# A change to a kernel

A Trainium2 kernel in raw Bass. Each change is traced through the code before it is run; then its result is given, and at the end why.

## The inputs

From the reference program:

~~~python
D_MODEL = 1024
BATCH = 1
SEQ = 256
DEPTH = 4
CHUNK = 64
N_MIXERS = 3
EPS = 1e-6
DSA_HEADS = 16
DSA_HEAD_DIM = D_MODEL // DSA_HEADS
IDX_HEADS = 8
IDX_DIM = 64
TOPK_MAX = 256
Q_BLOCK = CHUNK
DSA_IN = 3 * D_MODEL + IDX_HEADS * IDX_DIM + IDX_DIM + IDX_HEADS
NEG_INF = -1e30
RWKV_HEAD = 64
RWKV_HEADS = D_MODEL // RWKV_HEAD
LORA_DECAY = 64
LORA_A = 64
LORA_GATE = 128
GN_EPS = 64e-5
S5_GROUP = 16
S5_GROUPS = D_MODEL // S5_GROUP
S5_STATE = 64
DT_MIN = 1e-3
DT_MAX = 1e-1
D_FF = 2816
CONV_W = 3
N_A = (DEPTH + 2) // 3
N_B = (DEPTH + 1) // 3
N_C = DEPTH // 3
kernel_name = 'hybrid_dsa_rwkv7_s5_convffn'
~~~

The reference program's inputs, by name, type and shape:

~~~text
x: float32 [1, 256, 1024]
norm_mix: float32 [4, 1024]
norm_ffn: float32 [4, 1024]
dsa_w_in: float32 [2, 1024, 3656]
dsa_q_norm: float32 [2, 64]
dsa_k_norm: float32 [2, 64]
dsa_kidx_norm: float32 [2, 64]
dsa_w_out: float32 [2, 1024, 1024]
rwkv_mu: float32 [1, 6, 1024]
rwkv_w_rkv: float32 [1, 3, 1024, 1024]
rwkv_w0: float32 [1, 1024]
rwkv_w1: float32 [1, 1024, 64]
rwkv_w2: float32 [1, 64, 1024]
rwkv_a0: float32 [1, 1024]
rwkv_a1: float32 [1, 1024, 64]
rwkv_a2: float32 [1, 64, 1024]
rwkv_g1: float32 [1, 1024, 128]
rwkv_g2: float32 [1, 128, 1024]
rwkv_k_k: float32 [1, 1024]
rwkv_k_a: float32 [1, 1024]
rwkv_r_k: float32 [1, 16, 64]
rwkv_ln_g: float32 [1, 1024]
rwkv_ln_b: float32 [1, 1024]
rwkv_w_out: float32 [1, 1024, 1024]
s5_a_re: float32 [1, 64, 64]
s5_a_im: float32 [1, 64, 64]
s5_log_step: float32 [1, 64]
s5_b_re: float32 [1, 64, 64, 16]
s5_b_im: float32 [1, 64, 64, 16]
s5_c_re: float32 [1, 64, 16, 64]
s5_c_im: float32 [1, 64, 16, 64]
s5_d: float32 [1, 1024]
s5_w_glu: float32 [1, 1024, 2048]
s5_b_glu: float32 [1, 2048]
ffn_w_up: float32 [4, 1024, 5632]
ffn_conv_w: float32 [4, 3, 5632]
ffn_conv_b: float32 [4, 5632]
ffn_w_down: float32 [4, 2816, 1024]
~~~

## The kernel

This version passes the check below. Parts that the changes do not touch are left out, as marked.

~~~python
from contextlib import ExitStack
import numpy as np
import concourse.bass as bass
from concourse import mybir
ALU = mybir.AluOpType
ACT = mybir.ActivationFunctionType
AX_X = mybir.AxisListType.X
F32 = mybir.dt.float32
F32R = mybir.dt.float32r
P = 128
D = 1024
T = 256
DEPTH = 4
DC = D // P
# ... lines 15 to 22 left out
F = 2816
FC = F // P
MASKED = -1e30
TAKEN = -3e38
TILE = 256
SLOT = DC * TILE
NSLOT = 3
# ... lines 30 to 35 stand in the diff
NCH = T // CH
NLEV = 5
UNITS = 4
S5_L = 8
S5_N = T // S5_L
S5_G = 64
S5_C = 16
# ... lines 43 to 47 left out
for _name, _rows in (("norm_mix", DEPTH * DC), ("dsa_q_norm", 2), ("dsa_k_norm", 2), ("dsa_kidx_norm", 2),
# ... lines 49 to 51 left out
                     ("s5_b_glu", 2 * DC), ("ffn_conv_w", DEPTH * 3 * 2 * FC), ("ffn_conv_b", DEPTH * 2 * FC)):
# ... lines 53 to 68 left out
        self.sem, self.n = sem, 0
# ... lines 70 to 73 left out
class Plan:
    def __init__(self):
        self.tiles = []
        self.tile = {}
        self.used = {}
        self.split = {}
        self.split_tiles = []
        self.half = {}
        self.slot_dmas = [0] * NSLOT
        self.fills = [0] * NBANK
        self.bank = {}
    def weights(self, key, dmas=1, split=False):
# ... lines 86 to 92 stand in the diff
        self.slot_dmas[slot] += 16 * dmas
        self.tiles.append(key)
        self.tile[key] = (n, slot, self.slot_dmas[slot])
    def fill(self, key, bank):
        self.fills[bank] += 1
        self.bank[key] = (bank, self.fills[bank])
def make_plan(layers):
    plan = Plan()
    def simple(keys, dmas=1, split=False, nbank=NBANK):
        for i, key in enumerate(keys):
            plan.weights(key, dmas, split)
            plan.fill(key, plan.next % nbank)
            plan.next += 1
            plan.used[key] = ("bank_full", plan.bank[key])
    plan.next = 0
    for L in layers:
        kind = L % 3
        plan.next = 0
        if kind == 0:
            simple([(L, "i", i) for i in range(2)], split=True, nbank=DSA_BANKS)
            plan.weights((L, "s", 0))
            plan.fill((L, "s", 0), DSA_BANKS)
            plan.used[(L, "s", 0)] = ("bank_full", plan.bank[(L, "s", 0)])
            simple([(L, s, i) for s in "kqvo" for i in range(4)], split=True, nbank=DSA_BANKS)
        elif kind == 1:
            for s, i in RWKV_TILES:
                plan.weights((L, s, i), 3 if s in ("lora1", "lora2") else 1)
            for s, i, bank in RWKV_FILLS:
                plan.fill((L, s, i), bank)
            for s, i in RWKV_TILES:
                plan.used[(L, s, i)] = ("bank_full", plan.bank[(L, "g", 3) if s == "lora2" else (L, s, i)])
            for i, bank in enumerate(RWKV_OUT_BANKS):
                plan.weights((L, "o", i), split=True)
                plan.fill((L, "o", i), bank)
                plan.used[(L, "o", i)] = ("bank_full", plan.bank[(L, "o", i)])
# ... lines 128 to 134 stand in the diff
            for b in range(2):
                plan.fill((L, "down", m, b), DOWN_BANKS[m] + b)
            for g in range(3):
                plan.used[(L, "down", m, g)] = (("down_part", L), 2 * m + g + 1) if g < 2 else \
                    ("bank_full", plan.bank[(L, "down", m, 1)])
    return plan
def trunk(nc, A, out, layers=(0, 1, 2, 3)):
    plan = make_plan(layers)
    ctx = ExitStack()
    with ctx:
        sems = {}
        def sem(*name):
            if name not in sems:
                sems[name] = ctx.enter_context(nc.semaphore("_".join(str(x) for x in name)))
            return sems[name]
# ... lines 150 to 159 left out
        rstd = sb("rstd", T)
# ... lines 161 to 169 left out
        c_difference = sb("c_difference", S5_H, S5_C)
        eps = sb("eps", 3)
        area_at = -(-nc.sbuf_base // 64) * 64
        def placed(name, slot, shape, dtype=F32R):
            return nc.alloc_sbuf_tensor_at(name, [P, *shape], dtype, offset=area_at + int(slot * 2048) * 4)
        work = placed("work", 0, [20, 2048], F32)
        w_high = [placed(f"w_high{i}", s, [2, DC, P]) for i, s in enumerate((17, 18))]
# ... lines 177 to 184 stand in the diff
        banks = [psum[:, i, :] for i in range(8)]
        def slot_view(s, a, b):
            return work[:, s, 0:a * b].rearrange("p (a b) -> p a b", a=a)
        def col(name, i=0, r=0):
            i += PAR[name][0]
            return par[:, i:i + 1] if isinstance(r, int) else par[:, bass.ds(r * ROUND + i, 1)]
        def bank_of(key):
            return banks[plan.bank[key][0]]
        def wait_full(eng, key, more=0):
# ... lines 194 to 207 stand in the diff
            earlier = [x for x in layers if x < L and (name in mlp_names or x % 3 == 0)]
            return per_layer[name] * len(earlier)
        def signal(name):
            return sem(name[0]), since(*name) if len(name) > 1 else 0
        vector_step, pool_step, scalar_step = Marks(sem("vector_step")), Marks(sem("pool_step")), Marks(sem("scalar_step"))
        hT = slot_view(16, DC, T)
        sq = [slot_view(8, DC, T), slot_view(13, DC, T)]
        def updates(L, ffn=0):
            return 4 * (1 + 2 * layers.index(L) + ffn)
        freed = {}
        for L in layers:
            if L % 3 == 0:
                for i in range(4):
                    freed[(L, "q", i)] = (("q_raw", L), i + 1)
                    freed[(L, "k", i)] = (("k_scaled", L), i + 3)
                    freed[(L, "v", i)] = (("v_ready", L), i + 1)
                for i in range(2):
                    freed[(L, "i", i)] = (("qi_ready", L), i + 1)
                freed[(L, "s", 0)] = (("k_scaled", L), 2)
            if L % 3 == 1:
                for i in range(4):
                    for n, s in enumerate("krv"):
                        freed[(L, s, i)] = (("rkv_ready", L), 4 * n + i + 1)
                    freed[(L, "w", i)] = (("wa_ready", L), 4 * i + 2)
                    freed[(L, "a", i)] = (("wa_ready", L), 4 * i + 4)
                    freed[(L, "g", i)] = (("g_ready", L), i + 1)
                freed[(L, "lora1", 0)] = (("lora_ready", L), 3)
            if L % 3 == 2:
                for m in range(4):
                    freed[(L, "glu", 2 * m)] = (("glu_ready", L), m + 1)
                    freed[(L, "glu", 2 * m + 1)] = (("glu_gate", L), 2 * m + 2)
            else:
# ... lines 240 to 247 stand in the diff
        by_fill = {v: k for k, v in plan.bank.items()}
        def wait_free(pe, key):
            b, n = plan.bank[key]
            if n > 1:
                name, value = freed[by_fill[(b, n - 1)]]
                done, offset = signal(name)
                pe.wait_ge(done, value + offset)
        PER_ROUND = ROUND // NSLOT * 16
        def landed(eng, key, r=0):
            _, slot, count = plan.tile[key]
            eng.wait_ge(sem("weights_in", slot), r * PER_ROUND + count)
            return ring[:, slot, :].rearrange("p (k n) -> p k n", n=TILE)
# ... lines 260 to 266 stand in the diff
        def by_rows(key):
            return key[1] in ("k", "v")
        def wait_half(eng, key, after, r=0):
# ... lines 270 to 276 stand in the diff
                wait_used(eng, key, r)
        def half_done(key, mm, last_of_first):
            if last_of_first and key in plan.half:
                mm.then_inc(sem("tile_half"), 1)
        def rows_of(key):
            return min(DC, FC - key[3] * DC) if key[1] == "down" else DC
# ... lines 283 to 289 left out
        def round_weights(act, key, *blocks, r=0):
            n = plan.split[key]
            w = landed(act, key, r)
            for b in blocks or range(2):
                if n >= NSPLIT and b:
                    wait_used(act, plan.split_tiles[n - NSPLIT], r)
                elif n >= NSPLIT:
                    wait_half(act, plan.split_tiles[n - NSPLIT], key, r)
                raw, high, _ = split_part(key, b, w)
                act.activation(high, raw, ACT.Copy).then_inc(sem("w_rounded", b), 1)
        def rest_of_weights(eng, key, b, r=0):
            n = plan.split[key]
            w = ring[:, plan.tile[key][1], :].rearrange("p (k n) -> p k n", n=TILE)
            raw, high, low = split_part(key, b, w)
            eng.wait_ge(sem("w_rounded", b), r * ROUND + n + 1)
            eng.tensor_tensor(low, raw, high.bitcast(F32), ALU.subtract).then_inc(sem("w_split", b), 1)
        def ahead(split, eng, key, *block, r=0):
            n = plan.split[key] + NSPLIT
            if n < len(plan.split_tiles) and (plan.split_tiles[n][0] == key[0] or plan.split_tiles[n][0] % 3 == 0):
                split(eng, plan.split_tiles[n], *block, r=r)
        def split_weights(pe, key, b, r=0):
            n = plan.split[key]
            pe.wait_ge(sem("w_split", b), r * ROUND + n + 1)
            return w_high[n % NSPLIT][:, b], w_low[n % NSPLIT][:, b]
        def product(pe, out_, lhs, rhs, start, stop):
            pe.matmul(out_, lhs[0], rhs[0], start=start, stop=False, skip_group_check=True)
            pe.matmul(out_, lhs[0], rhs[1], start=False, stop=False, skip_group_check=True)
            return pe.matmul(out_, lhs[1], rhs[0], start=False, stop=stop, skip_group_check=True)
# ... lines 318 to 341 left out
        def round_early(act, n, m):
# ... lines 343 to 345 left out
            for c in (2 * m, 2 * m + 1):
                act.activation(early_parts[n % 2][0][:, c, :], xT[:, c, :], ACT.Identity,
# ... lines 348 to 350 left out
        def split_early(dve, n, m):
            first = DC * h_splits(n)
            for c in (2 * m, 2 * m + 1):
                high, low = (x[:, c, :] for x in early_parts[n % 2])
                dve.wait_ge(sem("early_rounded"), first + c + 1)
                dve.scalar_tensor_tensor(out=low, in0=xT[:, c, :], scalar=gain_col(n, c), in1=high.bitcast(F32),
# ... lines 357 to 385 left out
        def idle_turns(pe, n, bank=6):
            for _ in range(n):
                pe.transpose(banks[bank][:, 0:P], ident[:, :], ident[:, :])
        def norm_root(act, n):
            act.wait_ge(sem("mean_square"), n + 1)
            act.activation(rstd[:, :], banks[7][:, 0:T], ACT.Sqrt, bias=eps[:, 0:1]).then_inc(sem("root"), 1)
        def norm_scale(dve, n, gain, L, then=lambda c: None, in_psum=None, low_last=False):
            inverse = rstd[:, :] if in_psum is None else in_psum
            if n == 0:
                dve.wait_ge(sem("mean_square"), 1)
            else:
                dve.wait_ge(sem("root"), n + 1)
                dve.wait_ge(vector_step.sem, vector_step.mark(dve.reciprocal(inverse, rstd[:, :])))
# ... lines 399 to 411 left out
        def rest_of_h(dve, n, c):
            dve.wait_ge(sem("h_rounded"), DC * h_splits(n) + c + 1)
            dve.tensor_tensor(x_low[:, c, :], hT[:, c, :], x_high[:, c, :].bitcast(F32),
# ... lines 415 to 419 left out
        def norm_round(act, n, key):
            for c in range(DC):
                wait_h(act, n, c)
                act.activation(x_high[:, c, :], hT[:, c, :], ACT.Copy).then_inc(sem("h_rounded"), 1)
                if c == 0:
                    ahead(round_weights, act, key)
        def norm_index(L, ffn):
            return 2 * layers.index(L) + ffn
        def wait_h(eng, n, c=DC - 1):
            eng.wait_ge(sem("h_ready"), DC * n + c + 1)
        def wait_split_h(pe, n, c=DC - 1):
            pe.wait_ge(sem("h_split"), DC * h_splits(n) + c + 1)
        def project(pe, key, x, ready=None, halfway=None):
            wait_free(pe, key)
            parts = {}
            for k, b in chunks_and_blocks(DC, ready):
# ... lines 436 to 439 left out
                if b not in parts:
                    parts[b] = split_weights(pe, key, b) if key in plan.split else landed(pe, key)
                out_, start, stop = bank_of(key)[:, b * T:(b + 1) * T], k == 0 and (b == 0 or not ready), k == DC - 1
                if key in plan.split:
                    mm = product(pe, out_, (parts[b][0][:, k, :], parts[b][1][:, k, :]), (x[0][:, k, :], x[1][:, k, :]),
                                 start, stop)
                    half_done(key, mm, b == 0 and k == DC - 1)
                else:
                    mm = pe.matmul(out_, parts[b][:, k, b * P:(b + 1) * P], x[:, k, :], start=start, stop=stop,
                                   skip_group_check=True)
            mm.then_inc(sem("bank_full", plan.bank[key][0]), 1)
# ... lines 451 to 454 left out
        def project_tokens(pe, key, x, halfway, ready=None):
            wait_free(pe, key)
            n = plan.split[key] % NSPLIT
            for b in range(TT):
# ... lines 459 to 461 left out
                for k in range(DC):
# ... lines 463 to 466 left out
                    mm = product(pe, bank_of(key)[:, b * TILE:(b + 1) * TILE], (x[0][:, k, tok], x[1][:, k, tok]),
                                 (w_high[n][:, :, k, :], w_low[n][:, :, k, :]), k == 0, k == DC - 1)
                    half_done(key, mm, b == TT - 1 and k == DC // 2 - 1)
            mm.then_inc(sem("bank_full", plan.bank[key][0]), 1)
        def add_residual(dve, L, s):
            for m in range(4):
                if m < 3:
                    ahead(rest_of_weights, dve, (L, s, m), 0)
                wait_full(dve, (L, s, m))
                pair = xT[:, 2 * m:2 * m + 2, :]
                dve.tensor_tensor(pair, pair, bank_of((L, s, m))[:, :].rearrange("p (a b) -> p a b", a=2),
# ... lines 478 to 481 left out
            ahead(rest_of_weights, dve, (L, s, 3), 0)
        def add_down(dve, L):
            for m in range(4):
                for g in range(3):
                    if (m, g) != (3, 2):
                        ahead(rest_of_weights, dve, (L, "down", m, g), 0)
                    if before_s5(L) and 3 * m + g < LAST_PART:
                        s5_tables(dve, 3 * m + g)
                sums = psum[:, DOWN_BANKS[m]:DOWN_BANKS[m] + 2, :]
                if m < 3:
                    for b in range(2):
                        wait_full(dve, (L, "down", m, b))
                    pair = xT[:, 2 * m:2 * m + 2, :]
                    vector_step.mark(dve.tensor_tensor(pair, pair, sums[:, :, T:2 * T], ALU.add))
                    dve.wait_ge(vector_step.sem, vector_step.n)
                    dve.tensor_tensor(pair, pair, sums[:, :, 0:T], ALU.add).then_inc(sem("x_ready"), 1)
                else:
# ... lines 499 to 501 left out
                    for b in range(2):
                        wait_full(dve, (L, "down", 3, b))
                        dve.tensor_tensor(xT[:, 6 + b, :], xT[:, 6 + b, :], sums[:, b, 0:T],
# ... lines 505 to 509 left out
            ahead(rest_of_weights, dve, (L, "down", 3, 2), 0)
        def wait_slot(sp, key, r=0):
            n = plan.tile[key][0] - NSLOT
            if n >= 0:
                old = plan.tiles[n]
                if old in plan.split:
                    for b in range(2):
                        sp.wait_ge(sem("w_split", b), r * ROUND + plan.split[old] + 1)
                else:
                    wait_used(sp, old)
        def send(sp, key, pieces, r=0):
# ... lines 521 to 545 left out
        UP_TILES = FC
        LOOPED = UP_TILES // ROUND - 1
        REST = ROUND * (LOOPED + 1)
        def send_mlp(sp, L):
            up, down = A["ffn_w_up"][L], A["ffn_w_down"][L]
            def up_tile(k, r=0):
                c0 = k % 2 * F + k // 2 * TILE
                send(sp, (L, "up", k), lambda dst: [(dst, rows(up, c0 + r * (ROUND // 2 * TILE)))], r)
            for k in range(ROUND):
                up_tile(k)
            with sp.Fori(0, LOOPED) as r:
                for k in range(ROUND, 2 * ROUND):
                    up_tile(k, r)
            for k in range(REST, UP_TILES):
                up_tile(k)
            for m in range(4):
                for g in range(3):
                    kn = rows_of((L, "down", m, g))
                    send(sp, (L, "down", m, g),
                         lambda dst: [(dst[:, 0:kn, :], rows(down, m * TILE, g * DC, kn))])
        conv = work[:, 9:11, :].rearrange("p a b -> p (a b)")[:, 0:3 * 1024].rearrange(
            "p (j h c t) -> p j h c t", j=3, h=2, c=2)
        gated = work[:, 10:12, :].rearrange("p a b -> p (a b)")[:, 1024:2560].rearrange(
            "p (j c t) -> p j c t", j=3, c=2)
        def over_up_tiles(eng, pair):
            for j in range(ROUND // 2):
                pair(j, 0)
            with eng.Fori(0, LOOPED) as r:
                for j in range(ROUND // 2, ROUND):
                    pair(j, r)
            for j in range(REST // 2, UP_TILES // 2):
                pair(j, 0)
        PJ = ROUND // 2
        def before_s5(L):
            return L + 1 in layers and (L + 1) % 3 == 2
        def before_dsa(L):
            return L + 1 in layers and (L + 1) % 3 == 0
        def mlp_pe(pe, L):
            n = norm_index(L, 1)
            early = early_parts[1]
            def pair(j, r):
# ... lines 587 to 611 stand in the diff
            for m in range(4):
                for g in range(3):
                    if m == 0:
                        pe.wait_ge(sem("inner_ready"), min(4 * (g + 1), FC // 2) + since("inner_ready", L))
                    kn = rows_of((L, "down", m, g))
                    for b in range(2):
                        key = (L, "down", m, b)
# ... lines 619 to 621 left out
                        high, low = split_weights(pe, (L, "down", m, g), b)
                        for k in range(kn):
                            c = g * DC + k
                            first, last = g == 0 and k == 0, g == 2 and k == kn - 1
                            if m < 3:
                                pe.matmul(banks[bank][:, :], high[:, k, :], inner[:, :, c, :], start=first, stop=False,
                                          skip_group_check=True)
                                mm = pe.matmul(banks[bank][:, 0:T], low[:, k, :], inner_high[:, c, :], start=False,
                                               stop=last, skip_group_check=True)
                            else:
                                mm = product(pe, banks[bank][:, 0:T], (high[:, k, :], low[:, k, :]),
                                             (inner_high[:, c, :], inner_low[:, c, :]), first, last)
                        half_done((L, "down", m, g), mm, b == 0)
                        if g == 2:
# ... lines 636 to 641 stand in the diff
                act.activation(inner_high[:, at(2 * j, r), :], gated[:, j % 3], ACT.Copy).then_inc(sem("inner_rounded"), 1)
            def pair(j, r):
                if j == 0:
                    ahead(round_weights, act, (L, "up", 1))
# ... lines 646 to 662 stand in the diff
                    round_inner(j - 1, r)
            over_up_tiles(act, pair)
            round_inner(UP_TILES // 2 - 1, 0)
            for m in range(4):
                for g in range(3):
                    if (m, g) != (3, 2):
                        ahead(round_weights, act, (L, "down", m, g))
                    if before_s5(L):
                        s5_exponentials(act, 3 * m + g)
                if before_dsa(L):
                    round_early(act, norm_index(L, 1) + 1, m)
            ahead(round_weights, act, (L, "down", 3, 2))
        def at(c, r, n=2):
            return slice(c, c + n) if isinstance(r, int) else bass.ds(r * ROUND + c, n)
        def mlp_pool(pool, L):
            def rest_of_inner(j, r):
# ... lines 679 to 692 stand in the diff
                    ahead(rest_of_weights, pool, (L, "down", m, g), 1)
                    if before_s5(L):
                        s5_angles(pool, 3 * m + g)
        def scale_bank(dve, key, done, out_=None):
            wait_full(dve, key)
            pair = bank_of(key)[:, :].rearrange("p (a b) -> p a b", a=2)
            dve.tensor_tensor(pair if out_ is None else out_, pair, rstd[:, :].unsqueeze(1).to_broadcast([P, 2, T]),
                              ALU.mult).then_inc(done, 1)
        def mlp_dve(dve, L):
            def pair(j, r):
                if before_s5(L) and j == UP_TILES // 2 - 1:
                    dve.wait_ge(sem("params_turned"), 1)
# ... lines 705 to 716 stand in the diff
                            lag = 2 - tap
                            if tap == 1:
                                dve.wait_ge(sem("tap2_done"), r * (4 * PJ) + (4 * j + 2 * h + 2 + since("tap2_done", L)))
                                done = sem("tap1_done")
                            else:
                                dve.wait_ge(sem("tap1_done"), r * (4 * PJ) + (4 * j + 2 * h + b + 1 + since("tap1_done", L)))
# ... lines 723 to 737 stand in the diff
        v_tok = slot_view(2, TT, D)
        qiT = work[:, 3, 0:1024].rearrange("p (c t) -> p c t", t=T)
        kiT = work[:, 3, 1024:1280]
        ki_tok = work[:, 3, 1280:1536].rearrange("p (t n) -> p t n", t=TT)
        ki_sq = work[:, 3, 1536:1664].rearrange("p (t d) -> p t d", t=TT)
        k_tok = work[:, 12, 0:1024].rearrange("p (b t n) -> p b t n", b=2, t=TT)
# ... lines 744 to 760 left out
        x_parts = (x_high, x_low)
# ... lines 762 to 793 left out
        def dsa_pe(pe, L):
# ... lines 795 to 889 left out
            bank = bank_of(key)
# ... lines 891 to 895 left out
            mm.then_inc(sem("bank_full", plan.bank[key][0]), 1)
# ... lines 897 to 933 left out
        def dsa_act(act, L):
# ... lines 935 to 938 left out
            def square_k(i):
                key = (L, "k", i)
                ahead(round_weights, act, key, 0)
# ... lines 942 to 944 left out
                act.activation(qk_sq[:, i % 2, :], bank_of(key)[:, :], ACT.Square).then_inc(sem("k_raw"), 1)
                ahead(round_weights, act, key, 1)
# ... lines 947 to 950 left out
            def evict_q(g):
                key = (L, "q", g)
                ahead(round_weights, act, key, 0)
                wait_full(act, key)
                ahead(round_weights, act, key, 1)
# ... lines 956 to 959 left out
                act.activation(qk_sq[:, g % 2, :], bank_of(key)[:, :], ACT.Square)
                act.activation(qT[:, 2 * g:2 * g + 2, :].rearrange("p a b -> p (a b)"), bank_of(key)[:, :],
# ... lines 962 to 966 left out
            def evict_v(i):
                key = (L, "v", i)
                ahead(round_weights, act, key, 0)
                wait_full(act, key)
                ahead(round_weights, act, key, 1)
                act.activation(v_tok[:, :, i * TILE:(i + 1) * TILE],
                               bank_of(key)[:, :].rearrange("p (a b) -> p a b", a=TT),
# ... lines 974 to 1061 left out
        def dsa_dve(dve, L):
# ... lines 1063 to 1185 left out
            for g in range(GROUPS):
                pair = x_low[:, 2 * g:2 * g + 2, :].rearrange("p a b -> p (a b)")
                high = x_high[:, 2 * g:2 * g + 2, :].rearrange("p a b -> p (a b)")
                dve.wait_ge(sem("o_rounded"), g + 1 + since("o_rounded", L))
                dve.tensor_tensor(pair, banks[VALUE_BANK[g]][:, :], high.bitcast(F32), ALU.subtract).then_inc(sem("o_split"), 1)
# ... lines 1191 to 1284 left out
        def rwkv_pe(pe, L):
            def mix_ready(s, c):
                pe.wait_ge(sem("mixed"), MIXES.index(s) * DC + c + 1)
            def lora_first():
# ... lines 1289 to 1300 left out
                mm.then_inc(sem("bank_full", plan.bank[key][0]), 1)
            def lora_w_and_a(first):
                w = landed(pe, (L, "lora2", 0)).rearrange("p k n -> p (k n)")
                pe.wait_ge(sem("lora_ready"), 3)
                for i in (first, first + 1):
                    wait_free(pe, (L, "w", i))
                    wait_free(pe, (L, "a", i))
                    for b in range(2):
                        c = (2 * i + b) * P
                        for r, s in ((half_rows(0), "w"), (half_rows(1), "a")):
                            mm = pe.matmul(bank_of((L, s, i))[:, b * T:(b + 1) * T], w[r, c:c + P], hidden[r, 0:T],
                                           start=True, stop=True)
                            if b:
                                mm.then_inc(sem("bank_full", plan.bank[(L, s, i)][0]), 1)
            def lora_g():
                w = landed(pe, (L, "lora2", 0)).rearrange("p k n -> p (k n)")
                for i in range(4):
# ... lines 1318 to 1323 left out
                    mm.then_inc(sem("bank_full", plan.bank[key][0]), 1)
# ... lines 1325 to 1551 left out
            parts = {}
            def chunk(m, k):
# ... lines 1554 to 1561 left out
                if k == DC - 1:
                    mm.then_inc(sem("bank_full", plan.bank[key][0]), 1)
# ... lines 1564 to 1587 left out
        def rwkv_act(act, L):
# ... lines 1589 to 1623 left out
            act.activation(hidden[0:HALF, 0:T], bank_of(key)[0:HALF, 0:T], ACT.Tanh).then_inc(sem("lora_ready"), 1)
            act.activation(hidden[HALF:P, 0:T], bank_of(key)[HALF:P, 0:T], ACT.Copy).then_inc(sem("lora_ready"), 1)
            act.activation(hidden[:, T:2 * T], bank_of(key)[:, T:2 * T], ACT.Sigmoid).then_inc(sem("lora_ready"), 1)
# ... lines 1627 to 1707 left out
            def round_gated(q):
                pair = slice(2 * q, 2 * q + 2)
                act.wait_ge(sem("gated"), q + 1)
                act.activation(x_high[:, pair, :], gT[:, pair, :], ACT.Copy).then_inc(sem("y_rounded"), 1)
# ... lines 1712 to 1768 left out
        def rwkv_dve(dve, L):
# ... lines 1770 to 1932 left out
            def add_bonus(q):
                pair = slice(2 * q, 2 * q + 2)
                dve.wait_ge(sem("y_multiplied"), q + 1)
                dve.tensor_tensor(gT[:, pair, :], gT[:, pair, :], bonus[:, pair, :], ALU.add).then_inc(sem("gated"), 1)
# ... lines 1937 to 1959 left out
            by_groups([mask_products("T"), base, mask_products("AB"), *[step for steps in levels for step in steps], results])
# ... lines 1961 to 2030 left out
        def s5_load(pool, L, part):
            if part == 0:
                pool.wait_ge(sem("x_ready"), updates(L) - 4)
            for gh in range(2):
                r, g = half_rows(gh), slice(gh * S5_H, (gh + 1) * S5_H)
                if part == 0:
                    pool.dma_start(work[r, 6, STEP * S5_H:(STEP + 1) * S5_H],
                                   A["s5_log_step"][0:1, g].to_broadcast([HALF, S5_H])).then_inc(sem("s5_in", 0), 16)
# ... lines 2039 to 2046 left out
        def first_angle(pool):
            pool.wait_ge(sem("angles_ready"), 3)
            for v, value in ((0, 1.0), (1, 0.0)):
                pool_step.mark(pool.memset(grid[:, v, :, 0:1], value))
                pool_step.mark(pool.tensor_copy(grid[:, v, :, 1:2], small((U_RE, U_IM)[v] + S5_L - 1).unsqueeze(2)))
            pool.wait_ge(pool_step.sem, pool_step.n)
        def angle_products(pool, have, tmp):
# ... lines 2054 to 2057 left out
            for out_, v in ((dst, 0), (t, 1)):
                factor = grid[:, v, :, have:have + 1].unsqueeze(1).to_broadcast(shape)
                pool_step.mark(pool.tensor_tensor(out_, x, factor, ALU.mult))
            pool.wait_ge(pool_step.sem, pool_step.n)
        def angle_sums(pool, have, tmp, done=None):
# ... lines 2063 to 2065 left out
            for v, op in ((0, ALU.subtract), (1, ALU.add)):
                ins = pool.tensor_tensor(dst[:, v], dst[:, v], t[:, 1 - v], op)
                if done is None or v == 0:
                    pool_step.mark(ins)
            if done is not None:
                ins.then_inc(done, 1)
                pool.wait_ge(done, 4)
# ... lines 2073 to 2080 left out
        def s5_pool(pool, L):
            def add_fill(f):
                q, lag = divmod(f, 2)
                for v in range(2):
                    out_ = (FB, GC)[lag][q][:, v].rearrange("p g z -> p (g z)")
                    pool.wait_ge(sem("fill_products"), 3 * f + v + 2)
                    pool.tensor_tensor(out_, shared(f), out_,
                                       ALU.subtract if v == lag == 0 else ALU.add).then_inc(sem("fill_added"), 1)
            def mask_lags(k):
# ... lines 2090 to 2092 left out
                pool.tensor_tensor(lags, lags, causal[:, :].unsqueeze(1).unsqueeze(1).to_broadcast([P, 2, 4, GW]),
# ... lines 2094 to 2104 left out
            for i in range(NSPLIT):
                if i == 1:
                    pool.wait_ge(sem("x_state"), 4)
                rest_of_weights(pool, (L, "glu", i), 1)
            for i in range(8):
                ahead(rest_of_weights, pool, (L, "glu", i), 1)
# ... lines 2111 to 2129 left out
        def s5_act(act, L):
            act.wait_ge(sem("x_ready"), updates(L))
            act.activation(decay8.rearrange("p q (g n) -> p (q g) n", n=S5_N),
                           small(MAG_P + S5_L - 1).unsqueeze(2).to_broadcast([P, S5_H, S5_N]),
                           ACT.Copy).then_inc(sem("c_ready"), 1)
            def copy_lags(k):
                q, g0 = k // 2, k % 2 * 4
                act.wait_ge(sem("lag_full"), k + 1 if k < 4 else 4 + LAST_LAGS.index(k) + 1)
                lags = psum[:, LAG_BANK[k]:LAG_BANK[k] + 2, :]
# ... lines 2139 to 2142 left out
                for t in range(S5_L):
                    c = slice(t * S5_C, (t + 1) * S5_C)
                    ins = act.activation(TZ[q][:, :, g0:g0 + 4, c], lags.rearrange("p h (g t c) -> p t h g c", g=4, t=S5_L)[:, t],
                                         ACT.Identity, scale=causal[:, t * S5_C:t * S5_C + 1])
# ... lines 2147 to 2162 left out
            for q, n in ((0, 2), (2, 1), (3, 1)):
                act.activation(u_all[:, q:q + n].rearrange("p q h g n -> p q (h g n)"),
                               psum[:, U_BANKS[q]:U_BANKS[q] + n, :], ACT.Copy).then_inc(sem("u_done"), 1)
            copy_lags(0)
            for i in range(4, 16):
# ... lines 2168 to 2170 left out
                if i == 11:
                    round_weights(act, (L, "glu", 0))
# ... lines 2173 to 2176 left out
            round_weights(act, (L, "glu", 1))
# ... lines 2178 to 2183 left out
            for m in range(4):
# ... lines 2185 to 2187 left out
                act.activation(x_high[:, 2 * m:2 * m + 2, :], pair, ACT.Copy).then_inc(sem("gelu_rounded"), 1)
            for m in range(4):
                ahead(round_weights, act, (L, "glu", 2 * m))
                wait_full(act, (L, "glu", 2 * m + 1))
                for b in range(2):
                    c = 2 * m + b
                    act.activation(glu_gate[:, c, :], bank_of((L, "glu", 2 * m + 1))[:, b * T:(b + 1) * T], ACT.Sigmoid,
                                   bias=col("s5_b_glu", DC + c)).then_inc(sem("glu_gate"), 1)
                if m < 3:
# ... lines 2197 to 2204 stand in the diff
        def s5_turn_c(pe):
            pe.wait_ge(sem("s5_in", 1), 16 * S5_DMAS[1])
            pe.wait_ge(sem("a_ready"), 1)
            for v in range(2):
                for b in range(4):
                    mm = pe.transpose(banks[7 - v][:, b * P:(b + 1) * P], c_rows[:, v, b], ident[:, :])
                mm.then_inc(sem("params_turned"), 1)
        def s5_pe(pe, L):
# ... lines 2213 to 2224 left out
            def lag_tables(k):
# ... lines 2226 to 2230 left out
                elif k and k != 6:
# ... lines 2232 to 2250 left out
            def from_inputs():
                pe.wait_ge(sem("lag_masked"), 1)
                for g in range(S5_Q):
# ... lines 2254 to 2256 left out
                    for gh in range(2):
                        for q in range(4):
                            at = g % 4 * GW
                            mm = pe.matmul(banks[Y_BANKS[gh][g // 4]][strip_n(q), at:at + GW], u_all[:, q, gh, g],
                                           TZ[q][:, gh, g], start=False, stop=True, skip_group_check=True)
                    if g % 4 == 3:
                        mm.then_inc(sem("s5_y_full"), 1)
            def from_states():
                pe.wait_ge(sem("x_state"), 4)
                for half in range(2):
                    for g in range(half * 4, half * 4 + 4):
                        for v in range(2):
                            for q in range(4):
                                for gh in range(2):
                                    r, at = half_rows(gh), g % 4 * GW
                                    pe.matmul(banks[Y_BANKS[gh][g // 4]][strip_n(q), at:at + GW],
                                              V_all[r, q, v, g * S5_N:(g + 1) * S5_N], GC[q][r, v, g],
                                              start=g % 4 == 0 and v == 0, stop=False, skip_group_check=True)
# ... lines 2275 to 2327 left out
            for i in range(8):
                project(pe, (L, "glu", i), (x_high, x_low),
                        (lambda c: pe.wait_ge(sem("gelu_split"), c // 2 + 1)) if i == 0 else None)
        def s5_math(dve):
# ... lines 2332 to 2338 left out
            def next_powers(have, last):
# ... lines 2340 to 2342 left out
                for out_, v in ((dst, 0), (t, 1)):
                    factor = both[:, v, have - 1:have].unsqueeze(1).to_broadcast([P, 2, have, S5_H])
# ... lines 2345 to 2354 left out
        def s5_tables(dve, part):
# ... lines 2356 to 2404 left out
            if part in (7, 8):
                x, y = ((B_RE, B_IM), (B_IM, B_RE))[part - 7]
                dst = coef[:, (FB_RE, FB_DIFF)[part - 7]]
                x, y = (table(v, 1).to_broadcast([P, S5_L, S5_H]) for v in (x, y))
# ... lines 2409 to 2419 left out
        def products(dve, f, which=(0, 1, 2)):
            q, lag = divmod(f, 2)
            dst, raw = ((FB, b_raw), (GC, c_raw))[lag]
            g = slice(q * S5_Q, (q + 1) * S5_Q)
            shape = [P, S5_Q, S5_L, S5_C]
            both = (b_sum, c_difference)[lag]
            re, im, both = (x.unsqueeze(2).to_broadcast(shape) for x in (raw[:, 0, g], raw[:, 1, g], both[:, g]))
            real, difference, total = (near_coef[:, 3 * lag + v].rearrange("p k g -> p g k").unsqueeze(3).to_broadcast(shape)
# ... lines 2428 to 2443 left out
        def s5_dve(dve, L):
            step = vector_step
            then, tt, ts, next_powers = s5_math(dve)
            def toeplitz(k):
# ... lines 2448 to 2451 left out
                dve.tensor_tensor(TZ[q][:, :, g0:g0 + 4], psum[:, LAG_BANK[k]:LAG_BANK[k] + 2, :].rearrange("p h (g z) -> p h g z", g=4),
# ... lines 2453 to 2560 left out
        def load_params(q, names, signal_):
            for name in names:
                first, n = PAR[name]
                a = A[name]
                if name.startswith("dsa"):
                    row = first % P
                    both = par_rows[row:row + n, first // P, :].rearrange("r (h c) -> r h c", h=2)
                    q.dma_start(both, a.unsqueeze(1).to_broadcast([n, 2, HALF])).then_inc(sem(signal_), 16)
# ... lines 2569 to 2572 left out
                while r < n:
                    row = first + r
                    m = min(n - r, P - row % P)
                    q.dma_start(par_rows[row % P:row % P + m, row // P, :], flat[r:r + m, :]).then_inc(sem(signal_), 16)
# ... lines 2577 to 2736 left out
        def queries(dve, L):
            def then(c):
# ... lines 2739 to 2741 left out
                if c == DC + 1:
                    dve.wait_ge(vector_step.sem, vector_step.n)
                    scale_bank(dve, (L, "i", 0), sem("qi_ready"), qiT[:, 0:2, :])
                if c == DC + 2:
                    scale_bank(dve, (L, "i", 1), sem("qi_ready"), qiT[:, 2:4, :])
# ... lines 2747 to 2833 left out
~~~

## The check

Each version is built for the chip and then run in the instruction-level simulator with its race detector on. The run must end, and the outputs must be finite and agree with the reference within bounds. A version can fail by a data race, a semaphore race, a deadlock, NaN or inf, wrong values, a read of memory that it has not written, or a refusal by the build. The simulator fills memory that was never written with NaN and refuses most reads of bytes that still belong to an earlier tile. The race detector takes semaphore waits and drains, with what follows from them, as order. Queue order serves between TensorE's matmuls and transposes, except in the row-tile case below; on another engine it does not order a compute instruction's write after an earlier compute instruction's read, whatever the distance. It also counts as data races, when nothing orders them, two engines on one PSUM bank and 32-partition quadrant, reads included; two matmuls from different row tiles of one tiling mode into one bank and quadrant; and two Pool instructions in which different Q7 cores both read or both write the same 16 partitions, the cores being counted from each operand's start partition. A wait on an engine's compute instruction covers its earlier compute instructions. Most reads of SBUF or PSUM bytes last written under another tensor's name are refused, padding included.

## Change 1, to the kernel above

~~~diff
--- before.py
+++ after.py
@@ -30,6 +30,7 @@
 NSPLIT = 2
 ROUND = 6
 NBANK = 6
+UP_FILLS = 2
 DOWN_BANKS = (4, 0, 2, 4)
 DSA_BANKS = 2
 CH = 64
@@ -86,7 +87,7 @@
         if split:
             self.split[key] = len(self.split_tiles)
             self.split_tiles.append(key)
-            if key[1:2] + key[3:] != ("down", 2):
+            if key[1] != "up" and key[1:2] + key[3:] != ("down", 2):
                 self.half[key] = len(self.half) + 1
         n = len(self.tiles)
         slot = n % NSLOT
@@ -128,7 +129,11 @@
         else:
             simple([(L, "glu", i) for i in range(8)], split=True)
         plan.next = 0
-        simple([(L, "up", i) for i in range(2 * FC // 2)], split=True)
+        for i in range(FC):
+            plan.weights((L, "up", i), split=True)
+            for b in range(2):
+                plan.fill((L, "up", i, b), 2 * (i % (NBANK // 2)) + b)
+            plan.used[(L, "up", i)] = ("bank_full", plan.bank[(L, "up", i, 1)])
         for m in range(4):
             for g in range(3):
                 plan.weights((L, "down", m, g), split=True)
@@ -177,8 +182,8 @@
         w_low = [placed(f"w_low{i}", s, [2, DC, P]) for i, s in enumerate((19, 15))]
         inner = placed("inner", 0, [2, FC, T])
         inner_high, inner_low = inner[:, 0], inner[:, 1]
-        x_high = placed("x_high", 7, [DC, T])
-        x_low = placed("x_low", 8, [DC, T])
+        x_both = placed("x_both", 7, [2, DC, T])
+        x_high, x_low = x_both[:, 0], x_both[:, 1]
         early_parts = {ffn: (placed(f"early_high{ffn}", first, [DC, T]), placed(f"early_low{ffn}", first + 1, [DC, T]))
                        for ffn, first in ((0, 9), (1, 1))}
         psum = ctx.enter_context(nc.psum_tensor("psum", [P, 8, 512], F32))
@@ -194,14 +199,14 @@
             b, n = plan.bank[key]
             eng.wait_ge(sem("bank_full", b), more + n)
         per_layer = dict(tap2_done=2 * FC, tap1_done=2 * FC, taps_done=2 * FC, silu_done=FC // 2,
-                         inner_ready=FC // 2, inner_rounded=FC // 2, gated_done=FC // 2, down_part=8, scaled=2,
+                         inner_ready=FC // 2, inner_rounded=FC // 2, gated_done=FC // 2, down_part=8, halves_added=FC,
                          k_raw=4, k_sums=4, k_root=4, k_scaled=6, k_turned=5, k_normed=4, q_raw=4, q_sums=4, q_root=2,
                          q_scale=2, v_ready=4, qi_ready=2, ki_raw=4, ki_ready=1,
                          logits=3, relu_done=6, weighed=2,
                          att_full=8, att_masked=32, neg_max=8, exp_done=32, prob_normed=8,
                          pt_full=8, pt_copied=12, o_full=4, o_rounded=4, o_split=4)
         mlp_names = ("tap2_done", "tap1_done", "taps_done", "silu_done", "inner_ready", "inner_rounded", "gated_done",
-                     "down_part", "scaled")
+                     "down_part", "halves_added")
         def since(name, L):
             if name not in per_layer:
                 return 0
@@ -240,8 +245,11 @@
                 for m in range(4):
                     freed[(L, "o", m)] = (("x_ready",), updates(L) + m + 1)
             for j in range(FC // 2):
-                freed[(L, "up", 2 * j)] = (("taps_done", L), 4 * j + 2)
-                freed[(L, "up", 2 * j + 1)] = (("taps_done", L), 4 * j + 4)
+                for b in range(2):
+                    for h in range(2):
+                        i = 2 * j + h
+                        freed[(L, "up", i, b)] = ((("halves_added", L), i + 1) if 1 < i < FC - 3 else
+                                                  (("taps_done", L), 2 * i + 2 if i < 2 else 2 * FC))
             for m in range(4):
                 for b in range(2):
                     freed[(L, "down", m, b)] = (("x_ready",), updates(L, 1) + m + 1)
@@ -260,7 +268,7 @@
         def wait_used(eng, key, r=0):
             name, at = plan.used[key]
             if name == "bank_full":
-                eng.wait_ge(sem("bank_full", at[0]), r + at[1])
+                eng.wait_ge(sem("bank_full", at[0]), r * UP_FILLS + at[1])
             else:
                 done, offset = signal(name)
                 eng.wait_ge(done, at + offset)
@@ -270,7 +278,10 @@
             if by_rows(key) != by_rows(after):
                 wait_used(eng, key, r)
             elif key in plan.half:
-                eng.wait_ge(sem("tile_half"), r * ROUND + plan.half[key])
+                eng.wait_ge(sem("tile_half"), plan.half[key])
+            elif key[1] == "up":
+                bank, n = plan.bank[(*key, 0)]
+                eng.wait_ge(sem("bank_full", bank), r * UP_FILLS + n)
             elif key[1] == "down":
                 wait_full(eng, (key[0], "down", key[2], 0))
             else:
@@ -587,25 +598,31 @@
                 for h in range(2):
                     key = (L, "up", 2 * j + h)
                     if j >= PJ:
-                        name, value = freed[(L, "up", 2 * j + h - ROUND)]
+                        name, value = freed[(L, "up", 2 * j + h - NBANK // 2, 0)]
                         done, offset = signal(name)
-                        pe.wait_ge(done, r * (4 * PJ) + (value + offset))
+                        pe.wait_ge(done, r * ROUND + (value + offset))
                     else:
-                        wait_free(pe, key)
-                    bank = plan.bank[key][0]
+                        for b in range(2):
+                            wait_free(pe, (*key, b))
                     parts, first = {}, h == 0 and j < 2
-                    high, low = early if j == 0 else (x_high, x_low)
                     for c, b in chunks_and_blocks(DC, first):
                         if first and b == 0:
                             early_ready(pe, n, c) if j == 0 else wait_split_h(pe, n, c)
                         if b not in parts:
                             parts[b] = split_weights(pe, key, b, r)
-                        mm = product(pe, banks[bank][:, b * T:(b + 1) * T], (parts[b][0][:, c, :], parts[b][1][:, c, :]),
-                                     (high[:, c, :], low[:, c, :]), c == 0 and (b == 0 or not first), c == DC - 1)
-                        half_done(key, mm, b == 0 and c == DC - 1)
-                    mm.then_inc(sem("bank_full", bank), 1)
+                        high, low, bank = parts[b][0][:, c, :], parts[b][1][:, c, :], plan.bank[(*key, b)][0]
+                        if j == 0:
+                            mm = product(pe, banks[bank][:, 0:T], (high, low), (early[0][:, c, :], early[1][:, c, :]),
+                                         c == 0, c == DC - 1)
+                        else:
+                            pe.matmul(banks[bank][:, :], high, x_both[:, :, c, :], start=c == 0, stop=False,
+                                      skip_group_check=True)
+                            mm = pe.matmul(banks[bank][:, 0:T], low, x_high[:, c, :], start=False, stop=c == DC - 1,
+                                           skip_group_check=True)
+                        if c == DC - 1:
+                            mm.then_inc(sem("bank_full", bank), 1)
                 if before_s5(L) and j == UP_TILES // 2 - 2:
-                    s5_turn_a(pe)
+                    s5_turn_a(pe, L + 1)
                 if before_s5(L) and j == UP_TILES // 2 - 1:
                     s5_turn_c(pe)
             over_up_tiles(pe, pair)
@@ -636,6 +653,15 @@
                             mm.then_inc(sem("bank_full", bank), 1)
                     if g < 2:
                         mm.then_inc(sem("down_part"), 1)
+        def half_sums(key):
+            i = key[2]
+            if i < 2:
+                first = plan.bank[(*key, 0)][0]
+                return psum[:, first:first + 2, 0:T]
+            return banks[6 + i % 2 if i < FC - 2 else 2 + i % 2].rearrange("p (b t) -> p b t", b=2)
+        def halves(key):
+            first = plan.bank[(*key, 0)][0]
+            return psum[:, first:first + 2, :].rearrange("p b (a t) -> p b t a", a=2)
         def mlp_act(act, L):
             def round_inner(j, r):
                 act.wait_ge(sem("gated_done"), r * PJ + (j + 1 + since("gated_done", L)))
@@ -646,17 +672,13 @@
                 for h in range(2):
                     key = (L, "up", 2 * j + h)
                     if j:
-                        ahead(round_weights, act, key, 0, r=r)
-                        wait_full(act, key, r)
-                    else:
-                        act.wait_ge(sem("scaled"), h + 1 + since("scaled", L))
+                        ahead(round_weights, act, key, r=r)
+                    act.wait_ge(sem("halves_added"), r * ROUND + (2 * j + h + 1 + since("halves_added", L)))
                     for b in range(2):
                         c = h * FC + 2 * j + b
-                        act.activation(conv[:, j % 3, h, b, :], bank_of(key)[:, b * T:(b + 1) * T], ACT.Identity,
+                        act.activation(conv[:, j % 3, h, b, :], half_sums(key)[:, b], ACT.Identity,
                                        bias=col("ffn_conv_b", c + L * 2 * FC, r),
                                        scale=col("ffn_conv_w", c + (L * 3 + 2) * 2 * FC, r)).then_inc(sem("tap2_done"), 1)
-                    if j:
-                        ahead(round_weights, act, key, 1, r=r)
                 act.wait_ge(sem("taps_done"), r * (4 * PJ) + (4 * j + 2 + since("taps_done", L)))
                 act.activation(conv[:, j % 3, 0], conv[:, j % 3, 0], ACT.Silu).then_inc(sem("silu_done"), 1)
                 if j:
@@ -679,14 +701,24 @@
                 pool.wait_ge(sem("inner_rounded"), r * PJ + (j + 1 + since("inner_rounded", L)))
                 pool.tensor_tensor(inner_low[:, at(2 * j, r), :], gated[:, j % 3],
                                    inner_high[:, at(2 * j, r), :].bitcast(F32), ALU.subtract).then_inc(sem("inner_ready"), 1)
+            def gate_times_value(j, r):
+                pool.wait_ge(sem("silu_done"), r * PJ + (j + 1 + since("silu_done", L)))
+                pool.wait_ge(sem("taps_done"), r * (4 * PJ) + (4 * j + 4 + since("taps_done", L)))
+                if j >= 3:
+                    pool.wait_ge(sem("inner_ready"), r * PJ + (j - 2 + since("inner_ready", L)))
+                pool.tensor_tensor(gated[:, j % 3], conv[:, j % 3, 0], conv[:, j % 3, 1],
+                                   ALU.mult).then_inc(sem("gated_done"), 1)
             def pair(j, r):
-                for h in range(2):
-                    ahead(rest_of_weights, pool, (L, "up", 2 * j + h), 1, r=r)
+                ahead(rest_of_weights, pool, (L, "up", 2 * j), 1, r=r)
+                if j:
+                    gate_times_value(j - 1, r)
+                ahead(rest_of_weights, pool, (L, "up", 2 * j + 1), 1, r=r)
                 if j:
                     rest_of_inner(j - 1, r)
                 if before_s5(L) and j < PJ:
                     s5_load(pool, L + 1, j)
             over_up_tiles(pool, pair)
+            gate_times_value(UP_TILES // 2 - 1, 0)
             rest_of_inner(UP_TILES // 2 - 1, 0)
             for m in range(4):
                 for g in range(3):
@@ -705,12 +737,18 @@
                     dve.tensor_copy(small(A_RE, 2), banks[6][:, 0:2 * S5_H]).then_inc(sem("a_ready"), 1)
                 if j == 0:
                     for h in range(2):
-                        scale_bank(dve, (L, "up", h), sem("scaled"))
+                        both_full((L, "up", h), r)
+                        sums = half_sums((L, "up", h))
+                        dve.tensor_tensor(sums, sums, rstd[:, :].unsqueeze(1).to_broadcast([P, 2, T]),
+                                          ALU.mult).then_inc(sem("halves_added"), 1)
                     ahead(rest_of_weights, dve, (L, "up", 1), 0)
                 for h in range(2):
+                    key = (L, "up", 2 * j + h)
+                    sums = half_sums(key)
                     if j:
-                        ahead(rest_of_weights, dve, (L, "up", 2 * j + h), 0, r=r)
-                    bank = bank_of((L, "up", 2 * j + h))
+                        both_full(key, r)
+                        dve.tensor_reduce(out=sums, in_=halves(key), op=ALU.add, axis=AX_X).then_inc(sem("halves_added"), 1)
+                        ahead(rest_of_weights, dve, key, 0, r=r)
                     for tap in (1, 0):
                         for b in range(2):
                             c = h * FC + 2 * j + b
@@ -723,15 +761,13 @@
                                 done = sem("taps_done")
                             row = conv[:, j % 3, h, b, lag:T]
                             dve.scalar_tensor_tensor(
-                                out=row, in0=bank[:, b * T:(b + 1) * T - lag],
+                                out=row, in0=sums[:, b, 0:T - lag],
                                 scalar=col("ffn_conv_w", c + (L * 3 + tap) * 2 * FC, r),
                                 in1=row, op0=ALU.mult, op1=ALU.add).then_inc(done, 1)
-                dve.wait_ge(sem("silu_done"), r * PJ + (j + 1 + since("silu_done", L)))
-                dve.wait_ge(sem("taps_done"), r * (4 * PJ) + (4 * j + 4 + since("taps_done", L)))
-                if j >= 3:
-                    dve.wait_ge(sem("inner_ready"), r * PJ + (j - 2 + since("inner_ready", L)))
-                dve.tensor_tensor(gated[:, j % 3], conv[:, j % 3, 0], conv[:, j % 3, 1],
-                                  ALU.mult).then_inc(sem("gated_done"), 1)
+            def both_full(key, r):
+                for b in range(2):
+                    bank, n = plan.bank[(*key, b)]
+                    dve.wait_ge(sem("bank_full", bank), r * UP_FILLS + n)
             over_up_tiles(dve, pair)
             add_down(dve, L)
         qT, kT = slot_view(0, DC, T), slot_view(1, DC, T)
@@ -2197,8 +2233,9 @@
                     ahead(round_weights, act, (L, "glu", 2 * m + 1))
                 round_early(act, norm_index(L, 1), m)
             ahead(round_weights, act, (L, "glu", 7))
-        def s5_turn_a(pe):
+        def s5_turn_a(pe, L):
             pe.wait_ge(sem("s5_in", 0), 16 * S5_DMAS[0])
+            pe.wait_ge(sem("taps_done"), 2 * (FC - 4) + 2 + since("taps_done", L - 1))
             for v in range(2):
                 mm = pe.transpose(banks[6][:, v * S5_H:(v + 1) * S5_H], a_rows[:, v], ident[0:S5_H, 0:S5_H])
             mm.then_inc(sem("params_turned"), 1)
~~~

### Trace

1. Hunks in order.
- `UP_FILLS = 2`.
- "up" keys leave `plan.half`.
- Each up tile now fills two banks, `2 * (i % 3) + b`.
- `x_both` spans slots 7 and 8; `x_high` and `x_low` become slices of it.
- `halves_added=FC` replaces `scaled=2`.
- `freed` for up keys is rewritten per bank.
- `wait_used` and `wait_half` count by `UP_FILLS`.
- The PE up loop uses a 512-column moving operand.
- `half_sums` and `halves` are new views, `half_sums` from tile 2 on lying on banks 6 and 7, or 2 and 3 at the end.
- ACT waits `halves_added` and rounds both blocks before its taps.
- Pool takes over the gate product.
- DVE gains a `tensor_reduce` and loses the gate.
- `s5_turn_a` gains a `taps_done` wait.

2. Counting. FC=22, LOOPED=22//6-1=2, REST=18. Pairs 0-2 are unrolled, j=3..5 loops for r=0,1 (tiles 6-17), and pairs 9,10 follow (tiles 18-21). A bank pair repeats every 3 tiles, so a round of six gives each bank two fills, which matches `r * UP_FILLS`. Bank index and sum parity are unchanged by adding six. `halves_added` rises once per tile, 22 in all: two from the j=0 scaling, 20 from reduces.

3. Matmul arithmetic and legality. For j>0, `high` times `x_both[:, :, c, :]` puts high·x_high in columns 0:256 and high·x_low in 256:512; `low` times `x_high` adds to 0:256. All three products are present. Output is 512 fp32, one bank. `start=c == 0` clears that bank alone, and each b owns its bank, so the old `b == 0 or not first` guard is unneeded. At j=0 only 0:T is written, and `half_sums` reads only 0:T there. Could x_low be unwritten at j=1? `wait_split_h(pe, n, c)` comes first for each c on tile 2; later tiles follow it. Bytes are written and read under the one name `x_both`.

4. Reduce legality. `halves` is [P,2,256,2], partition plus three free dims; the output [P,2,256] is fp32 in one bank. There is one PSUM tensor input, which the Trainium skill's PSUM page permits for VectorE, and 4-byte PSUM writes are allowed. The j=0 scaling has one PSUM and one SBUF input.

5. PE reusing fill banks. Tile 3 (banks 0,1) waits on tile 0, `taps_done` 2; tile 4 on tile 1, `taps_done` 4; tile 5 on tile 2, `halves_added` 3. In the loop, j=3,h=0 uses `freed[(L,"up",3,0)]`: `halves_added` 4 + 6r. The last tile, 21, waits for tile 18: 19. That reduce has then read both banks. DOWN m=0 takes banks 4,5, last filled by tile 20, whose entry is `taps_done` 44; tiles 19 and 21 also give 44, which covers the sums parked in banks 2 and 3. The down loop's own free wait lies in lines left out.

6. Sum banks. Tile 2's sums sit in bank 6, and tile 4's reduce overwrites them. Is DVE's own tap read ordered? Tile 3's tap 0 waits `tap1_done` from tile 3's tap 1, an instruction later than all tile 2 taps, so they are covered. ACT's reads are covered by DVE's wait for both `tap2_done` increments. Those waits also keep ACT and DVE off one bank at once. DVE reading its own reduce is ordered through `halves_added`, ACT, `tap2_done`.

7. End tiles. Tile 20 reduces banks 4,5 into bank 2, which held tile 19's halves. Tile 19's reduce is complete, because DVE waited for tile 19's `tap2_done`, itself behind `halves_added` 20. Tile 21 goes from 0,1 into 3 likewise. PE's last use of 2,3 in the up phase was tile 19.

8. S5 transposes in bank 6 after pair 9: the wait is 2*18+2=38, both rows of tile 18, the last user of bank 6. `since("taps_done", L - 1)` with L+1 passed is the current layer. DVE reaches tile 18 without `params_turned`, which it needs only at j=10, so there is no cycle. `s5_turn_c` writes bank 7, last used by tile 19; `a_ready` is a DVE increment after tile 19's taps.

9. Earlier users of banks 6 and 7: `norm_root` reads bank 7 before `root`, which DVE waited for; PE writes there precede the `bank_full` of tiles 2 and 3.

10. Gate on Pool: conv and gated are SBUF, all partitions, same start, so each Q7 core keeps its own. Inputs wait on `silu_done` and `taps_done` 4j+4. Suspicion: `gate_times_value(2, 1)` at j=3, r=1 is real pair 5, yet `if j >= 3` skips the `inner_ready` wait before it overwrites gated[2]. Is pair 2's read by `rest_of_inner(2)` finished? Pool's later `rest_of_inner(3)` waits `inner_rounded` 4, which ACT raises after `gated_done` 4, raised by gate(3), issued on Pool after `rest_of_inner(2)`. Hence that read is covered. ACT's own read was covered by `inner_rounded` 3.

11. Conv reuse. ACT's tap2 of pair j overwrites conv[j%3], which Pool's gate j-3 read. ACT's `round_inner(j-2)` in pair j-1 waited `gated_done` j-1, so the read is done. DVE taps follow tap2. DVE's dropped `silu_done` wait matters for later DVE writes: `add_down` first calls `rest_of_weights`, waiting a `w_rounded` that ACT issues after `round_inner(10)`, hence after gate 10. S5 tables are therefore ordered behind it.

12. Weight splitting. Rounding tile i+2 block 0 waits the fill of (i,0); block 1 waits `wait_used` on (i,1). Both banks are marked at c=DC-1. `tile_half` now counts only non-up keys on both sides. Dropping `r * ROUND` is harmless, since every key met with r nonzero is an up tile.

13. Deadlock in pair j. Pool splits 2j+2 (ACT rounds it first thing), then gate(j-1) needs from the other engines only pair j-1's silu and taps, then splits 2j+3. ACT rounds 2j+3 after PE's tile 2j+1, split in pair j-1. ACT's `round_inner(j-1)` waits the gate, which Pool reaches before anything ACT still owes. DVE reduces before its weight split. No cycle appears. At tile 0, waiting for bank 1 too only delays PE, which already needs every xT chunk.

14. Weighing. No fault was found on the printed lines. The riskiest new access is Pool's overwrite of gated[2] in round r=1 with its guard skipped, closed by `rest_of_inner` waiting `inner_rounded`; next is bank 2/3 reuse by tiles 20 and 21, closed by DVE's wait for tile 19's `tap2_done` and, against the later down fills, by the `taps_done` 2*FC entries. Left-out users of `scaled` or of old up bank keys are a residual risk. The forecast is that the version passes.

Verdict before the run: it passes the check (chance of passing: 83 in 100).

### Result

The version passed the check. It also gave the right result on a Trainium2 chip.

## Why change 1 passed

A near version failed with a data race:

~~~text
PsumBankConflict: PSUM bank conflict (core 0): PE WRITE(psum) and the earlier DVE WRITE(psum) both use PSUM bank 6, partitions 0-31, and nothing orders them: the earlier instruction is DVE instruction #799 and engine PE is only synchronized with DVE instructions through #794.
Prior Instruction I-17071 : DVE TensorReduce wait:S[bank_full_1]>=31 out=[dt.float32@psum_set+3072:[[4096, 128], [1, 512]]] in=[dt.float32@psum_set:[[4096, 128], [512, 2], [1, 256], [256, 2]]] op=AluOpType.add axis=AxisListType.X  update:S[halves_added]++1
[cut]
~~~

From that version to this one:

~~~diff
--- before.py
+++ after.py
@@ -623,5 +623,5 @@
                             mm.then_inc(sem("bank_full", bank), 1)
                 if before_s5(L) and j == UP_TILES // 2 - 2:
-                    s5_turn_a(pe)
+                    s5_turn_a(pe, L + 1)
                 if before_s5(L) and j == UP_TILES // 2 - 1:
                     s5_turn_c(pe)
@@ -2234,6 +2234,7 @@
                 round_early(act, norm_index(L, 1), m)
             ahead(round_weights, act, (L, "glu", 7))
-        def s5_turn_a(pe):
+        def s5_turn_a(pe, L):
             pe.wait_ge(sem("s5_in", 0), 16 * S5_DMAS[0])
+            pe.wait_ge(sem("taps_done"), 2 * (FC - 4) + 2 + since("taps_done", L - 1))
             for v in range(2):
                 mm = pe.transpose(banks[6][:, v * S5_H:(v + 1) * S5_H], a_rows[:, v], ident[0:S5_H, 0:S5_H])
~~~

The place most easily broken is PSUM bank 6. The change parks the sums of even up tiles there, because `half_sums` returns `banks[6 + i % 2 ...]` for tiles 2 to 19, while `s5_turn_a` still transposes parameters into `banks[6]` after pair 9.

PE's waits on fill banks do not reach that far. In pair 9, tile 19 waits for tile 16's reduce, `halves_added` 17, yet tile 18's reduce writes bank 6 later.

The near version shows the gap. The message names a PE write to bank 6 and a DVE TensorReduce reading from bank 0 and writing offset 3072, which is 6 * 512. That is bank 6. Tiles 6, 12 and 18 reduce from bank 0 into it, and only tile 18 lies beyond the wait on `halves_added` 17. PE was synchronized only through DVE #794, and the reduce is #799.

The added wait, `2 * (FC - 4) + 2` = 38 on `taps_done`, is the second tap-0 result of tile 18. It follows the reduce and every reader of those sums. Tiles 20 and 21 park in banks 2 and 3, so no later sum enters bank 6. DVE needs `params_turned` only in pair 10, so no cycle forms.

The deciding rule comes from the message and the PSUM page of the Trainium skill: two engines must not use one bank and quadrant at the same time.

The trace in hindsight. The forecast was right. Step 8 decided it: it took up the bank 6 transposes, recounted 2*18+2=38, named tile 18 as the last user and ruled out a cycle through `params_turned`. The near version's message confirms that this wait is needed.

Step 8 is incomplete: `banks[7 - v]` makes `s5_turn_c` write bank 6 as well as bank 7, and its `a_ready` wait covers DVE's copy out of bank 6. Step 14 ranked the Pool gate above the bank 6 transposes, where the near version broke.

Steps 5 and 9 rested partly on left-out lines, the down loop's free wait and the earlier users of banks 6 and 7. The pass settles those doubts and the one about leftover users of `scaled`.

To carry over. When a change parks intermediate results in a PSUM bank that another phase also uses, check that the other phase's first write waits for the last reader of the parked data. Waits on the matmul's own fill banks may stop several tiles short of it.
